# A change to a kernel

A Trainium2 kernel in Tile. Each change is traced through the code before it is run; then its result is given, and at the end why.

## The inputs

From the reference program:

~~~python
D_MODEL = 1024
BATCH = 1
SEQ = 1024
DEPTH = 2
GRID_W = 64
ROPE_THETA = 10000.0
Q_BLOCK = 128
EPS = 1e-6
GQA_HEADS = 8
GQA_KV_HEADS = 2
GQA_GROUP = GQA_HEADS // GQA_KV_HEADS
GQA_HEAD_DIM = D_MODEL // 16
GQA_Q_W = GQA_HEADS * GQA_HEAD_DIM
GQA_KV_W = GQA_KV_HEADS * GQA_HEAD_DIM
MLA_HEADS = 8
MLA_NOPE_DIM = D_MODEL // 16
MLA_ROPE_DIM = D_MODEL // 32
MLA_V_DIM = D_MODEL // 16
MLA_QK_DIM = MLA_NOPE_DIM + MLA_ROPE_DIM
MLA_Q_RANK = (3 * D_MODEL) // 8
MLA_KV_RANK = D_MODEL // 4
MLA_OUT_W = MLA_HEADS * MLA_V_DIM
D_FF = 4 * D_MODEL
SPLIT_SIZES = (GQA_Q_W, GQA_KV_W, GQA_KV_W, MLA_Q_RANK, MLA_KV_RANK, MLA_ROPE_DIM, 2 * D_MODEL)
IN_W = sum(SPLIT_SIZES)
SPLIT_POINTS = [int(v) for v in np.cumsum(SPLIT_SIZES)[:-1]]
kernel_name = "hybrid_gqa_mla_sandwich_encoder"
_drawn_inputs = setup_inputs
def setup_inputs(seed: int = 0) -> dict:
    key = jax.random.key(seed)
    ks = jax.random.split(key, 20)
    f32 = jnp.float32
    def w(k, fan_in, fan_out):
        return jax.random.normal(k, (DEPTH, fan_in, fan_out), f32) * fan_in ** -0.5
    def gain(k, n):
        return 1.0 + 0.05 * jax.random.normal(k, (DEPTH, n), f32)
    return {
        "x": jax.random.normal(ks[0], (BATCH, SEQ, D_MODEL), f32),
        "w_in": w(ks[1], D_MODEL, IN_W),
        "b_gate": 0.1 * jax.random.normal(ks[2], (DEPTH, 2 * D_MODEL), f32),
        "q_norm_g": gain(ks[3], GQA_HEAD_DIM),
        "k_norm_g": gain(ks[4], GQA_HEAD_DIM),
        "q_a_norm_g": gain(ks[5], MLA_Q_RANK),
        "kv_a_norm_g": gain(ks[6], MLA_KV_RANK),
        "w_q_up": w(ks[7], MLA_Q_RANK, MLA_HEADS * MLA_QK_DIM),
        "w_kv_up": w(ks[8], MLA_KV_RANK, MLA_HEADS * (MLA_NOPE_DIM + MLA_V_DIM)),
        "w_branch_a": w(ks[9], GQA_Q_W, D_MODEL),
        "w_branch_b": w(ks[10], MLA_OUT_W, D_MODEL),
        "w_o": w(ks[11], D_MODEL, D_MODEL),
        "w_ffn_up": w(ks[12], D_MODEL, D_FF),
        "w_ffn_down": w(ks[13], D_FF, D_MODEL),
        "pre_mix_g": gain(ks[14], D_MODEL),
        "post_mix_g": gain(ks[15], D_MODEL),
        "pre_ffn_g": gain(ks[16], D_MODEL),
        "post_ffn_g": gain(ks[17], D_MODEL),
    }
def setup_inputs(seed=0):
    import zlib
    import numpy as np
    out = dict(_drawn_inputs(seed))
    spreads = {}
    factors = {'k_norm_g': 2.802, 'q_a_norm_g': 4.168}
    for name, (base, spread) in spreads.items():
        noise = np.random.default_rng([zlib.crc32(name.encode()), seed]).standard_normal(out[name].shape)
        drawn = base * np.exp(spread * noise) if base else spread * noise
        out[name] = __import__('jax').numpy.asarray(drawn.astype(out[name].dtype))
    for name, factor in factors.items():
        out[name] = (out[name] * factor).astype(out[name].dtype)
    return out
~~~

## The kernel

This version passes the check below. Parts that the changes do not touch are left out, as marked.

~~~python
import math
from contextlib import ExitStack
import concourse.bass as bass
import concourse.tile as tile
from concourse import mybir
from concourse.masks import make_identity
from concourse._compat import with_exitstack
F16 = mybir.dt.float16
F32 = mybir.dt.float32
I32 = mybir.dt.int32
AF = mybir.ActivationFunctionType
ALU = mybir.AluOpType
# ... lines 13 to 15 left out
EPS = 1e-6
TC_ARGS = dict(schedule_with_timeline_sim=True)
PSC = 16384.0
ENGINES = {mybir.EngineType.PE, mybir.EngineType.DVE, mybir.EngineType.Activation, mybir.EngineType.Pool}
# ... lines 20 to 22 left out
NST = 2
# ... lines 24 to 36 left out
):
    nc = tc.nc
    V, S, G, TE, SY = nc.vector, nc.scalar, nc.gpsimd, nc.tensor, nc.sync
    depth = w_in.shape[0]
    D = 1024
    sb = ctx.enter_context(tc.tile_pool(name="sb", bufs=1))
# ... lines 43 to 48 left out
    def mt(shape, dt=F16):
        return sb.tile(shape, dt, tag="m", name=nm("m"), bufs=NM)
    def ptt(shape, dt=F16):
        return sb.tile(shape, dt, tag="pt", name=nm("pt"), bufs=NPT)
    def wt(shape, dt=F16):
        return sb.tile(shape, dt, tag="w", name=nm("w"), bufs=NW)
    def wk(shape=(128, 1024), dt=F32):
        return sb.tile(list(shape), dt, tag="p", name=nm("p"), bufs=NP)
    def gt(shape, dt=F32):
        return sb.tile(shape, dt, tag="g", name=nm("g"), bufs=NG)
    def sm(n=1, dt=F32):
        if n <= 4:
            return sb.tile([128, 4], dt, tag="sm", name=nm("sm"), bufs=28)[:, :n]
        return sb.tile([128, 16], dt, tag="sm16", name=nm("sm16"), bufs=7)[:, :n]
    def sc(n=1):
        assert n <= 4
        return sb.tile([128, 4], F32, tag="sc", name=nm("sc"), bufs=8)[:, :n]
    def lay(n):
        return sb.tile([128, 4], F32, tag="lay", name=nm("lay"), bufs=32)[:, :n]
    def psA(cols=1024):
        return ps.tile([128, 1024], F32, tag="A", name=nm("A"), bufs=2)[:, :cols]
    def psB():
        return ps.tile([128, 4, 128], F32, tag="B", name=nm("B"), bufs=4)
# ... lines 72 to 80 left out
    SY.dma_start(out=cosb, in_=cos_b.rearrange("(b p) d -> p b d", p=128))
    SY.dma_start(out=sinb, in_=sin_b.rearrange("(b p) d -> p b d", p=128))
    def ts(o, i, s1, op0, s2=None, op1=None, e=V):
        if op1 is None:
            e.tensor_scalar(out=o, in0=i, scalar1=s1, scalar2=None, op0=op0)
        else:
            e.tensor_scalar(out=o, in0=i, scalar1=s1, scalar2=s2, op0=op0, op1=op1)
    def tt(o, a, b, op, e=V):
        e.tensor_tensor(out=o, in0=a, in1=b, op=op)
    def mul(o, a, b, e=V):
        tt(o, a, b, ALU.mult, e)
    def sub(o, a, b, e=V):
        tt(o, a, b, ALU.subtract, e)
    def add(o, a, b, e=V):
        tt(o, a, b, ALU.add, e)
    def stt(o, a, s, b, op0, op1):
        V.scalar_tensor_tensor(out=o, in0=a, scalar=s, in1=b, op0=op0, op1=op1)
    def act(o, i, f=AF.Copy, **k):
        S.activation(o, i, f, **k)
# ... lines 100 to 106 left out
    def rsqrt(v, n, scale=None):
        u = sm(n, I32)
        ts(u, v.bitcast(I32), -0.5, ALU.mult, float(0x5F1FFFF9), ALU.add)
        y = u.bitcast(F32)
        def yyv(y):
            h = sm(n)
            if n == 1:
                stt(h, y, v, y, ALU.mult, ALU.mult)
            else:
                mul(h, y, y)
                mul(h, h, v)
            return h
        c, y1 = sm(n), sm(n)
        ts(c, yyv(y), -0.703952253, ALU.mult, 0.703952253 * 2.38924456, ALU.add)
        mul(y1, y, c)
        h = yyv(y1)
        p, y2 = sm(n), sm(n)
        ts(p, h, 0.375, ALU.mult, -1.25, ALU.add)
        if n == 1:
            ts(p, p, h, ALU.mult, 1.875, ALU.add)
        else:
            mul(p, p, h)
            ts(p, p, 1.875, ALU.add)
        if scale is None:
            mul(y2, y1, p)
        else:
            stt(y2, p, scale, y1, ALU.mult, ALU.mult)
        return y2
    def bcast(ap, n):
        return ap.to_broadcast([128, n])
    def wprep_steps(blocks, alloc, res, cut=1):
        nb = len(blocks)
        hs, ls, parts = [], [], []
# ... lines 140 to 143 left out
        for b in blocks:
            _, nk, n = b.shape
            sts.append(sb.tile([128, 2048], F32, tag="st", name=nm("st"), bufs=NST)[:, : nk * n])
            SY.dma_start(out=sts[-1].rearrange("p (k n) -> p k n", n=n), in_=b)
        yield 1
        for b, st in zip(blocks, sts):
            _, nk, n = b.shape
# ... lines 151 to 153 left out
            for j in range(cut):
                p = slice(j * m, j * m + m)
                i = len(parts)
                parts.append((st[:, p], flat(h)[:, p], flat(lo)[:, p]))
                act(parts[i][1], parts[i][0], AF.Square, accum_out=fs[:, i : i + 1])
                yield 1
        f1 = fs
        if nb * cut > 1:
            f1 = sm()
            V.tensor_reduce(out=f1, in_=fs, axis=AX.X, op=ALU.add)
            yield 1
            yield 1
        pd = psB()[:, 0, :]
        TE.matmul(pd[:, 0:1], ones, f1, start=True, stop=True)
        f2, s, inv = lay(1), lay(1), lay(1)
        V.tensor_copy(out=f2, in_=pd[:, 0:1])
        pow2(f2, 1, s, inv)
        res += [hs, ls, inv, f2]
        yield 1
        for i in range(len(parts) + 1):
            if i < len(parts):
                st, h, _ = parts[i]
                if cut > PC:
                    ts(h, st, s, ALU.mult, 1.0, ALU.mult, G)
                else:
                    act(h, st, AF.Copy, scale=s)
            if i:
                st, h, lo = parts[i - 1]
                stt(lo, st, s, h, ALU.mult, ALU.subtract)
            yield 1
    def wprep(blocks, alloc):
        res = []
        for _ in wprep_steps(blocks, alloc, res):
            pass
        return res
    def load_gain(gd, n, alloc=mt):
        g = alloc([128, n], F32)
        SY.dma_start(out=g, in_=gd.unsqueeze(0).broadcast_to([128, n]))
        return g
    def gain_b2(g, n, k):
        m, b = sm(), lay(1)
        V.tensor_reduce(out=m, in_=g, axis=AX.X, op=ALU.max, apply_absolute_value=True)
        mul(b, m, m)
        ts(b, b, float(k), ALU.mult)
        return b
    def transposes(src, n, w=128):
        tp = psB()
        for i in range(n):
            TE.transpose(tp[:w, i, :], src[:, i * w : (i + 1) * w], ident)
        return tp
    def utiles():
        return {(kh, th, hl): mt([128, 4, 512]) for th in range(2) for kh in range(2) for hl in range(2)}
    def rstd(srcs, k):
        n = len(srcs)
        ss, v = sm(n), sm(n)
        for i, src in enumerate(srcs):
            act(gt([128, 1024], F16), src, AF.Square, accum_out=ss[:, i : i + 1])
        ts(v, ss, 1.0 / k, ALU.mult, EPS, ALU.add)
        return rsqrt(v, n)
    def prenorm(tb0, xts, uns, g, su, U, now=True):
        n = len(xts)
        rs = sm(n)
        ts(rs, rstd(xts, D), su, ALU.mult)
        for i in range(n):
            tb = tb0 + i
            stt(uns[i], xts[i], rs[:, i : i + 1], g, ALU.mult, ALU.mult)
            if now:
                feature_major(tb, uns[i], U)
    def feature_major(tb, un, U):
        th, c0 = tb // 4, (tb % 4) * 128
        for kh in range(2):
            tp = transposes(un[:, kh * 512 : (kh + 1) * 512], 4)
            h = U[kh, th, 0][:, :, c0 : c0 + 128]
            act(h, tp)
            sub(U[kh, th, 1][:, :, c0 : c0 + 128], tp, h)
    def postnorm(tb0, srcs, g, xsrc, xdst, e):
        xts = []
        for i in range(len(srcs)):
            xt = wk()
            SY.dma_start(out=xt, in_=xsrc[(tb0 + i) * 128 : (tb0 + i + 1) * 128, :])
            xts.append(xt)
        r = rstd(srcs, D)
        for i, t in enumerate(srcs):
            stt(t, t, r[:, i : i + 1], g, ALU.mult, ALU.mult)
            add(t, t, xts[i], e)
            SY.dma_start(out=xdst[(tb0 + i) * 128 : (tb0 + i + 1) * 128, :], in_=t)
        return xts
    def kview(w, k0, nk, c0, n):
        return w[k0 * 128 : (k0 + nk) * 128, c0 : c0 + n].rearrange("(k p) n -> p k n", p=128)
    def mm3(o, lh, ll, rh, rl, first, last):
        TE.matmul(o, lh, rh, start=first, stop=False)
        TE.matmul(o, lh, rl, start=False, stop=False)
        TE.matmul(o, ll, rh, start=False, stop=last)
# ... lines 247 to 256 stand in the diff
        SY.dma_start(out=g2[:, 1, :], in_=k_norm_g[l].unsqueeze(0).broadcast_to([128, 64]))
        cs = mt([128, 2, 8, 64], F32)
        SY.dma_start(out=cs[:, 0], in_=cos_a.rearrange("(b p) d -> p b d", p=128))
        SY.dma_start(out=cs[:, 1], in_=sin_a.rearrange("(b p) d -> p b d", p=128))
        tabs = []
        sk, iqk = lay(1), lay(1)
        b2gq, b2gk = (gain_b2(g2[:, i, :], 64, k) for i, k in enumerate((1, 64)))
        pow2(b2gk, 1, sk, iqk)
        ts(g2[:, 1, :], g2[:, 1, :], sk, ALU.mult)
        for i in range(2):
            tb_ = mt([128, 2, 8, 64], F32)
            mul(tb_[:, 0], cs[:, 0], g2[:, i, :].unsqueeze(1).to_broadcast([128, 8, 64]))
            o = tb_[:, 1].rearrange("p b (a h d) -> p b a h d", a=2, h=2)
            s_ = cs[:, 1].rearrange("p b (a h d) -> p b a h d", a=2, h=2)
            gg = g2[:, i, :].rearrange("p (a h d) -> p a h d", a=2, h=2)
            for h in range(2):
                mul(o[:, :, :, h, :], s_[:, :, :, h, :], gg[:, :, 1 - h, :].unsqueeze(1).to_broadcast([128, 8, 2, 16]))
            tabs.append(tb_)
        U0 = [[U[k // 4, th, 0] for k in range(8)] for th in range(2)]
        U1 = [[U[k // 4, th, 1] for k in range(8)] for th in range(2)]
        def proj(pa, tb, wh, wl):
            th, c0 = tb // 4, (tb % 4) * 128
            for k in range(8):
                mm3(pa, U0[th][k][:, k % 4, c0 : c0 + 128], U1[th][k][:, k % 4, c0 : c0 + 128],
                    wh(k), wl(k), k == 0, k == 7)
        def rope_a(z, b_, tab, tbs, nh):
            q6 = z.rearrange("p t (h a e d) -> p t h a e d", h=nh, a=2, e=2)
            b6 = b_.rearrange("p t (h a e d) -> p t h a e d", h=nh, a=2, e=2)
            n = tbs.stop - tbs.start
            sn = tab[:, 1, tbs, :].rearrange("p t (a e d) -> p t a e d", a=2, e=2)
            for a in range(2):
                for e in range(2):
                    mul(b6[:, :, :, a, e, :], q6[:, :, :, a, 1 - e, :],
                        sn[:, :, a, e, :].unsqueeze(2).to_broadcast([128, n, nh, 16]), G)
            q4 = z.rearrange("p t (h d) -> p t h d", d=64)
            mul(q4, q4, tab[:, 0, tbs, :].unsqueeze(2).to_broadcast([128, n, nh, 64]))
        def twice(z, b_, nh):
            qd = gt([128, nh, 2, 64])
            z, b_ = (t.rearrange("p (h d) -> p h d", d=64) for t in (z, b_))
# ... lines 296 to 302 stand in the diff
        KHH, KLL = mt([128, 2, 1024]), mt([128, 2, 1024])
        VA = mt([128, 2, 8, 128])
        ivA = lay(1)
        c, b2, sv, cv = sc(), sm(), sc(), sc()
        mul(c, winv, su_inv)
        mul(b2, f2, b2u)
# ... lines 309 to 315 stand in the diff
                proj(pa, tb, lambda k: wkvh[:, k, :], lambda k: wkvl[:, k, :])
# ... lines 317 to 322 stand in the diff
            ss, v = sm(8), sm(8)
            V.tensor_reduce(out=ss, in_=b_.rearrange("p t (h d) -> p (t h) d", d=64), axis=AX.X, op=ALU.add)
            ts(v, ss, 1.0 / 64, ALU.mult, EPS, ALU.add)
            r = rsqrt(v, 8)
            q3 = z.rearrange("p t (h d) -> p (t h) d", d=64)
            mul(q3, q3, r.unsqueeze(2).to_broadcast([128, 8, 64]))
            rope_a(z, b_, tabs[1], slice(th * 4, th * 4 + 4), 2)
            for t in range(4):
                tb = th * 4 + t
                tp = transposes(twice(z[:, t], b_[:, t], 2), 2)
                o = KHH[:, :, tb * 128 : (tb + 1) * 128]
                act(o, tp[:, :2, :])
# ... lines 335 to 343 stand in the diff
        b2cq, b2ck = gain_b2(gqk[:, :384], 384, 384), gain_b2(gqk[:, 384:], 256, 256)
        qh, ql, qinv, f2q = wq
        kh_, kl_, kinv, f2kr = wkv
        b2kr, icq, ick = lay(1), lay(1), lay(1)
        c2, cs2, b2, s = sc(2), sc(2), sm(2), sm(2)
        mul(b2kr, f2kr, b2u)
        for i, (g_, f2, inv, ic, k) in enumerate(((b2cq, f2q, qinv, icq, 384), (b2ck, f2kr, kinv, ick, 256))):
            mul(b2[:, i : i + 1], f2, b2u)
            mul(b2[:, i : i + 1], b2[:, i : i + 1], g_)
            ts(b2[:, i : i + 1], b2[:, i : i + 1], 1.0 / k, ALU.mult)
            pow2(b2[:, i : i + 1], 1, s[:, i : i + 1], ic)
            mul(c2[:, i : i + 1], inv, su_inv)
        mul(cs2, c2, s)
        CQ = {(th, hl): mt([128, 3, 512]) for th in range(2) for hl in range(2)}
        CK = [mt([128, 2, 1024]) for hl in range(2)]
        kro = sb.tile([128, 8, 32], F32, tag="kro", name=nm("kro"))
        ssc = sm(16)
        for tb in range(8):
            th, c0 = tb // 4, (tb % 4) * 128
            pa = psA()
            proj(pa[:, :384], tb, lambda k: qh[k // 4][:, k % 4, :], lambda k: ql[k // 4][:, k % 4, :])
            proj(pa[:, 512:800], tb, lambda k: kh_[k // 4][:, k % 4, :], lambda k: kl_[k // 4][:, k % 4, :])
            cn = wk()
            stt(cn[:, :384], pa[:, :384], cs2[:, 0:1], gqk[:, :384], ALU.mult, ALU.mult)
            stt(cn[:, 384:640], pa[:, 512:768], cs2[:, 1:2], gqk[:, 384:], ALU.mult, ALU.mult)
            act(cn[:, 640:672], pa[:, 768:800], AF.Copy, scale=c2[:, 1:2])
            sq = gt([128, 1024], F16)
            act(sq[:, :384], pa[:, :384], AF.Square, scale=c2[:, 0:1], accum_out=ssc[:, tb : tb + 1])
            act(sq[:, 384:640], pa[:, 512:768], AF.Square, scale=c2[:, 1:2], accum_out=ssc[:, 8 + tb : 9 + tb])
            rope_b(kro[:, tb, :].unsqueeze(1), cn[:, 640:672].unsqueeze(1), cn[:, 672:704].unsqueeze(1), tb, 1, G)
            for o0, n, dst in ((0, 3, [CQ[th, hl][:, :, c0 : c0 + 128] for hl in range(2)]),
                               (384, 2, [CK[hl][:, :, tb * 128 : (tb + 1) * 128] for hl in range(2)])):
                tp = transposes(cn[:, o0 : o0 + n * 128], n)
                act(dst[0], tp[:, :n, :])
                sub(dst[1], tp[:, :n, :], dst[0])
        vc = sm(16)
        ts(vc[:, :8], ssc[:, :8], 1.0 / 384, ALU.mult, EPS, ALU.add)
        ts(vc[:, 8:], ssc[:, 8:], 1.0 / 256, ALU.mult, EPS, ALU.add)
        rc = sb.tile([128, 16], F32, tag="rc", name=nm("rc"))
        rsc = sb.tile([128, 4, 8], F32, tag="rsc", name=nm("rsc"))
        V.tensor_copy(out=rc, in_=rsqrt(vc, 16))
# ... lines 385 to 391 stand in the diff
                mul(b2, f2, b2u)
                mul(b2, b2, b2gq)
                pow2(b2, 1, s, iq)
                c, cz, kp = lay(1), lay(1), lay(1)
                mul(c, inv, su_inv)
                mul(cz, c, s)
                mul(kp, iq, iqk)
                ts(kp, kp, 0.125, ALU.mult)
                q_c[cb] = c, cz, kp
            pa = psB().rearrange("p a b -> p (a b)")[:, :256]
            proj(pa, tb, lambda k: wh[:, k, :], lambda k: wl[:, k, :])
            q_live[cb, tb] = pa
        def q_evac(cb, tb):
            pa = q_live[cb, tb]
            c, cz, _ = q_c[cb]
            if tb % 4 == 0:
                q_ss[cb, tb // 4] = sm(16)
            zz = gt([128, 2, 1, 256])
            z, b_ = zz[:, 0], zz[:, 1]
            act(b_[:, 0, :], pa, AF.Square, scale=c)
            act(z[:, 0, :], pa, AF.Copy, scale=cz)
            V.tensor_reduce(out=q_ss[cb, tb // 4][:, (tb % 4) * 4 : (tb % 4) * 4 + 4],
                            in_=b_[:, 0, :].rearrange("p (h d) -> p h d", d=64), axis=AX.X, op=ALU.add)
            rope_a(z, b_, tabs[0], slice(tb, tb + 1), 4)
            q_live[cb, tb] = twice(z[:, 0], b_[:, 0], 4)
        def q_trans(cb, tb):
            c0 = (tb % 4) * 128
            tp = transposes(q_live.pop((cb, tb)), 4)
            o = Q[cb, tb // 4][:, :, c0 : c0 + 128]
            act(o, tp)
            sub(o[64:128], tp[64:128], o[64:128])
        def q_kappa(cb, th):
            v = sm(16)
            ts(v, q_ss.pop((cb, th)), 1.0 / 64, ALU.mult, EPS, ALU.add)
            r = rsqrt(v, 16)
            ts(kq[:, cb, th, :, 0], r, q_c[cb][2], ALU.mult)
            ts(kq[:, cb, th, :, 1], kq[:, cb, th, :, 0], -1.0, ALU.mult)
# ... lines 429 to 436 left out
        bg = gt([16, 128])
        SY.dma_start(out=bg, in_=b_gate[l].rearrange("(n p) -> n p", p=128))
        pd = psD()
        TE.transpose(pd[:, :16], bg, ident[:16, :16])
        nbg = sb.tile([128, 16], F32, tag="nbg", name=nm("nbg"), bufs=1)
        V.tensor_copy(out=nbg, in_=pd[:, :16])
# ... lines 443 to 445 left out
        def gate_matmuls(n):
            for _ in range(n):
                g, i = divmod(gate_pos[0], 24)
                nb, n2, th = g // 4, g // 2 % 2, g % 2
                wh, wl = wg[nb][0][0], wg[nb][1][0]
# ... lines 451 to 453 left out
                lw = (wh, wh, wl)[v][:, k, n2 * 128 : (n2 + 1) * 128]
                TE.matmul(gate_live[g], lw, U[k // 4, th, (0, 1, 0)[v]][:, k % 4, :], start=(i == 0), stop=(i == 23))
                gate_pos[0] += 1
        gate_scale = {}
        def gate_out(g):
            nb, n, th = g // 4, g // 2, g % 2
            if nb not in gate_scale:
                gate_scale[nb] = lay(1)
                mul(gate_scale[nb], wg[nb][2], su_inv)
            e = gt([128, 512])
            act(e, gate_live.pop(g), AF.Identity, scale=gate_scale[nb], bias=nbg[:, n : n + 1])
            SY.dma_start(out=gates_d[l][n, :, th * 512 : (th + 1) * 512], in_=e)
        def gate_weights(nb):
            wg.append([])
            yield from in_weights(1440 + nb * 256, wg[nb], GCUT)
        def qkA(h, qb):
            def f(o):
                st = Q[h // 4, qb // 4][:, h % 4, (qb % 4) * 128 : (qb % 4 + 1) * 128]
                for n in range(2):
                    oo = o[:, n * 512 : (n + 1) * 512]
                    TE.matmul(oo, st, KHH[:, h // 4, n * 512 : (n + 1) * 512], start=True, stop=False)
                    TE.matmul(oo, st, KLL[:, h // 4, n * 512 : (n + 1) * 512], start=False, stop=True)
# ... lines 476 to 487 left out
        def mla_weights():
# ... lines 489 to 491 left out
            b2, b3 = sm(), sm()
# ... lines 493 to 502 left out
        def mla_qweights(i):
# ... lines 504 to 506 left out
            b2, s, iq, cq = sm(), lay(1), lay(1), lay(1)
# ... lines 508 to 516 left out
        def prep_mm(pr, tb):
# ... lines 518 to 523 left out
            pd = psD()
# ... lines 525 to 531 left out
        def prep_evac(pr, tb):
# ... lines 533 to 535 left out
            pd = prep[pr, tb]
# ... lines 537 to 539 left out
            kv = pd[:, 192:448].rearrange("p (i d) -> p i d", d=128)
# ... lines 541 to 560 left out
        YA = [[mt([128, 2, 1024]) for hl in range(2)] for i in range(2)]
        YB = []
# ... lines 563 to 568 left out
        units, live, PTs, av, pend = [], {}, {}, [], []
# ... lines 570 to 579 left out
        def expo(u):
            pa, nb = live[u]
            P, su = wk(), sm()
            act(P, pa, AF.Exp, scale=units[u][1][:, 0:1], bias=nb, accum_out=su)
            live[u] = (P, su)
        def norm(u):
            P, su = live[u]
# ... lines 587 to 590 left out
        def trans(u):
            P = live.pop(u)
# ... lines 593 to 633 left out
        with tc.manual_schedule(engines=ENGINES):
# ... lines 635 to 692 left out
    def rope_b(o, r, tmp, tb, nh, e_=V):
# ... lines 694 to 702 left out
    def mid_weights(l, hold):
        ws, wo = [[], []], [[]]
        hold["mid"] = (ws, wo)
        return [lambda cut, w=w, r=r: wprep_steps([kview(w[l], 2 * i, 2, 0, 1024) for i in range(2)], mt, r, cut)
                for w, r in ((w_branch_a, ws[0]), (w_branch_b, ws[1]))] + [lambda cut: wo_weights(l, 0, wo[0], cut)]
    def wo_weights(l, n, res, cut=1):
        return wprep_steps([kview(w_o[l], 4 * i, 4, n * 512, 512) for i in range(2)], (wt, ptt)[n], res, cut)
    def branches(l, YA, ivA, YB, ivB, mw):
        wo = mw[1]
        wo.append([])
        for _ in wo_weights(l, 1, wo[1]):
            pass
        ws = []
        for (h, lo, inv, _), iv in zip(mw[0], (ivA, ivB)):
# ... lines 717 to 719 left out
        res = []
        for th in range(2):
            mf = [mt([128, 2, 512], F32) for _ in range(4)]
            ms = sm(8)
            for n in range(8):
# ... lines 725 to 729 left out
                for i, Y in ((0, YA), (1, YB)):
                    wh, wl, c = ws[i]
                    for k in range(4):
                        mm3(pa[:, i * 512 : (i + 1) * 512],
                            wh[k // 2][:, k % 2, n * 128 : (n + 1) * 128], wl[k // 2][:, k % 2, n * 128 : (n + 1) * 128],
                            Y[k // 2][0][:, k % 2, th * 512 : (th + 1) * 512],
                            Y[k // 2][1][:, k % 2, th * 512 : (th + 1) * 512], k == 0, k == 3)
                for i in range(2):
                    stt(gab[:, i, :], pa[:, i * 512 : (i + 1) * 512], ws[i][2], gab[:, i, :], ALU.mult, ALU.mult)
                o = mf[n // 2][:, n % 2, :]
                add(o, gab[:, 0, :], gab[:, 1, :])
                act(gab[:, 0, :], o, AF.Square, accum_out=ms[:, n : n + 1])
            f1 = sm()
            V.tensor_reduce(out=f1, in_=ms, axis=AX.X, op=ALU.add)
            pd = psB()[:, 0, :]
            TE.matmul(pd[:, 0:1], ones, f1, start=True, stop=True)
            b2, s, inv = sm(), lay(1), lay(1)
            V.tensor_copy(out=b2, in_=pd[:, 0:1])
            pow2(b2, 1, s, inv)
            M = {(kh, hl): mt([128, 4, 512]) for kh in range(2) for hl in range(2)}
            for n in range(8):
                o = mf[n // 2][:, n % 2, :]
                h = M[n // 4, 0][:, n % 4, :]
                act(h, o, AF.Copy, scale=s)
                stt(M[n // 4, 1][:, n % 4, :], o, s, h, ALU.mult, ALU.subtract)
            res.append((M, inv))
        return res, wo
    def out_proj(l, res, wo, g_post, xsrc, g_pre, su, U, others, after):
        pas, mos, xs, ss, v = {}, {}, {}, {}, {}
        def product(i):
            tb, n = divmod(i, 2)
            M, _ = res[tb // 4]
            c0 = (tb % 4) * 128
            if n == 0:
                pas[tb] = psA()
            h, lo, _, _ = wo[n]
# ... lines 766 to 769 left out
        def square(src, o):
            act(gt([128, 1024], F16), src, AF.Square, accum_out=o)
        def evac(tb):
            if tb % 2 == 0:
                ss[tb // 2] = sm(2)
            mos[tb], c, pa = wk(), sm(2), pas.pop(tb)
            for n in range(2):
                mul(c[:, n : n + 1], res[tb // 4][1], wo[n][2])
                act(mos[tb][:, n * 512 : (n + 1) * 512], pa[:, n * 512 : (n + 1) * 512], AF.Copy, scale=c[:, n : n + 1])
            square(mos[tb], ss[tb // 2][:, tb % 2 : tb % 2 + 1])
        def load(tb):
            xs[tb] = wk()
            SY.dma_start(out=xs[tb], in_=xsrc[tb * 128 : (tb + 1) * 128, :])
        with tc.manual_schedule(engines=ENGINES):
            load(0), load(1)
            for p in range(5):
                a, b = 2 * p - 2, 2 * p - 1
                nxt = [lambda i=i: product(4 * p + i) if p < 4 else after(i) for i in range(4)]
                nxt[0]()
                if p:
                    evac(b)
                    m = sm(2)
                    ts(m, ss[p - 1], 1.0 / D, ALU.mult, EPS, ALU.add)
                    r = rsqrt(m, 2)
                    s2 = sm(2)
                    for i, tb in enumerate((a, b)):
                        stt(mos[tb], mos[tb], r[:, i : i + 1], g_post, ALU.mult, ALU.mult)
                        add(mos[tb], mos[tb], xs[tb], (G, V)[i])
                        SY.dma_start(out=x1[l][tb * 128 : (tb + 1) * 128, :], in_=mos[tb])
                    for i, tb in ((1, b), (0, a)):
                        square(mos[tb], s2[:, i : i + 1])
                next(others, 0)
                nxt[1]()
                if p:
                    next(others, 0)
                    m = sm(2)
                    ts(m, s2, 1.0 / D, ALU.mult, EPS, ALU.add)
                    r = rsqrt(m, 2, su)
                    for i, tb in enumerate((a, b)):
                        stt(xs[tb], mos[tb], r[:, i : i + 1], g_pre, ALU.mult, ALU.mult)
                nxt[2]()
                if p < 4:
                    evac(2 * p)
                next(others, 0)
                if p:
                    feature_major(a, xs[a], U)
                    feature_major(b, xs[b], U)
                    if p < 4:
                        load(2 * p), load(2 * p + 1)
                nxt[3]()
                if p == 0:
# ... lines 821 to 835 stand in the diff
                for (a, r) in ((0, 0), (0, 1), (1, 0)):
                    lw = (wh, wl)[a][:, k, f * 128 : (f + 1) * 128]
                    for i, th in enumerate(ths):
                        TE.matmul(pa[:, i * 512 : (i + 1) * 512], lw, U[k // 4, th, r][:, k % 4, :],
                                  start=(k == 0 and a == 0 and r == 0), stop=(k == 7 and a == 1))
        def up_scale(wu, b):
            c = lay(1)
            mul(c, wu[b][2], su_inv)
            return c
        def relu2(h, pa, c, o):
            act(h, pa, AF.Relu, scale=c)
            act(h, h, AF.Square, accum_out=o)
        def up_first(i, th=0):
            b, f = divmod(i, 2)
            if th == 0 and i == 0:
                st[0] = [], sm(8), [up_scale(wup0, 0)]
            hf, hs, cs = st[0]
            if th == 0 and i == 2:
                cs.append(up_scale(wup0, 1))
            if th == 0:
# ... lines 856 to 863 stand in the diff
            for b in range(2):
                c = up_scale(wu, b)
# ... lines 866 to 930 stand in the diff
        s, inv = lay(1), lay(1)
        pow2(b2, 1, s, inv)
# ... lines 933 to 982 stand in the diff
        'pre_mix_g', 'post_mix_g', 'pre_ffn_g', 'post_ffn_g']
def _rope_tables(seq, rot, grid_w=64, theta=10000.0):
    import numpy as np
    rows = seq // grid_w
    row = np.repeat(np.arange(rows, dtype=np.float32), grid_w)
    col = np.tile(np.arange(grid_w, dtype=np.float32), rows)
    half = rot // 2
    inv = np.float32(theta) ** (-np.arange(0, half, 2, dtype=np.float32) / np.float32(half))
    ar = row[:, None] * inv[None, :].astype(np.float32)
    ac = col[:, None] * inv[None, :].astype(np.float32)
    ang = np.concatenate([ar, ar, ac, ac], axis=-1).astype(np.float32)
    sign = np.concatenate([-np.ones(half // 2), np.ones(half // 2)] * 2).astype(np.float32)
    return np.cos(ang).astype(np.float32), (np.sin(ang) * sign).astype(np.float32)
def kernel(**inputs):
    import numpy as _np
    import concourse.bacc as _bacc
    import concourse.tile as _tile
    from concourse import mybir as _mybir
    from concourse.bass_utils import run_bass_kernel_spmd as _run
    nc = _bacc.Bacc("TRN2", target_bir_lowering=False, num_devices=1)
    arrays, args = {}, []
    def put(name, a):
        arrays[f"in_{name}_dram"] = a
        args.append(nc.dram_tensor(f"in_{name}_dram", a.shape, _mybir.dt.from_np(a.dtype), kind="ExternalInput").ap())
# ... lines 1007 to 1009 left out
    cb, sb_ = _rope_tables(1024, 32)
    for name, a in (("cos_a", ca), ("sin_a", sa), ("cos_b", cb), ("sin_b", sb_)):
# ... lines 1012 to 1017 left out
~~~

## The check

Each version is built for the chip and then run in the instruction-level simulator with its race detector on. The run must end, and the outputs must be finite and agree with the reference within bounds. A version can fail by a data race, a semaphore race, a deadlock, NaN or inf, wrong values, a read of memory that it has not written, or a refusal by the build. The simulator fills memory that was never written with NaN and refuses most reads of bytes that still belong to an earlier tile. Tile gives a tile its slot at its first write; tiles of one tag take their slots in the order in which the code first writes them, while other ready work may be reordered; a deadlock over slots is found when the kernel is built.

## Change 1, to the kernel above

~~~diff
--- before.py
+++ after.py
@@ -247,10 +247,9 @@
     x1 = [dr.tile([1024, D], F32, tag=f"x1{i}", name=f"x1{i}") for i in range(depth)]
     x2 = [dr.tile([1024, D], F32, tag=f"x2{i}", name=f"x2{i}") for i in range(depth - 1)] + [out]
     gates_d = [dr.tile([16, 128, 1024], F32, tag=f"gd{i}", name=f"gd{i}") for i in range(depth)]
-    def mix_weights(l):
-        w = [[], []]
-        return w, [wprep_steps([kview(w_in[l], 0, 8, c, 256)], wt, r) for c, r in zip((512, 0), w)]
-    def mixer(l, U, su_inv, b2u, w1, wnext):
+    def kv_weights(l, res):
+        return wprep_steps([kview(w_in[l], 0, 8, 512, 256)], ptt, res)
+    def mixer(l, U, su_inv, b2u, wkv_, late, wnext):
         wi = w_in[l]
         g2 = mt([128, 2, 64], F32)
         SY.dma_start(out=g2[:, 0, :], in_=q_norm_g[l].unsqueeze(0).broadcast_to([128, 64]))
@@ -296,7 +295,7 @@
             add(qd[:, :, 0, :], z, b_)
             add(qd[:, :, 1, :], z, b_, G)
             return qd.rearrange("p h e d -> p (h e d)")
-        (wkvh,), (wkvl,), winv, f2 = w1[0]
+        (wkvh,), (wkvl,), winv, f2 = wkv_
         wq, wkv = [], []
         steps_q = wprep_steps([kview(wi, 4 * i, 4, 768, 384) for i in range(2)], ptt, wq)
         steps_kv = wprep_steps([kview(wi, 4 * i, 4, 1152, 288) for i in range(2)], mt, wkv)
@@ -309,7 +308,7 @@
         pow2(b2, 1, sv, ivA)
         mul(cv, c, sv)
         for th in range(2):
-            z, b_ = wk([128, 4, 128]), wk([128, 4, 128])
+            z, b_ = gt([128, 4, 128]), gt([128, 4, 128])
             for t in range(4):
                 tb = th * 4 + t
                 pa = psA(256)
@@ -317,6 +316,8 @@
                 act(z[:, t, :], pa[:, :128], AF.Copy, scale=c)
                 act(VA[:, 0, tb, :], pa[:, 128:256], AF.Copy, scale=cv)
                 stt(VA[:, 1, tb, :], pa[:, 128:256], cv, VA[:, 0, tb, :], ALU.mult, ALU.subtract)
+            if th == 0:
+                late()
             for _ in (steps_q, steps_kv)[th]:
                 pass
             act(b_, z, AF.Square)
@@ -335,9 +336,10 @@
                 sub(KLL[:, :, tb * 128 : (tb + 1) * 128], tp[:, :2, :], o)
         def in_weights(c, res, cut=1):
             return wprep_steps([kview(wi, 0, 8, c, 256)], wt, res, cut)
-        w1.append([])
-        for _ in in_weights(256, w1[2]):
-            pass
+        w1 = [[], []]
+        for i in range(2):
+            for _ in in_weights(i * 256, w1[i]):
+                pass
         gqk = mt([128, 640], F32)
         SY.dma_start(out=gqk[:, :384], in_=q_a_norm_g[l].unsqueeze(0).broadcast_to([128, 384]))
         SY.dma_start(out=gqk[:, 384:], in_=kv_a_norm_g[l].unsqueeze(0).broadcast_to([128, 256]))
@@ -385,7 +387,7 @@
         Q, wg, q_live, q_c, q_ss = {}, [], {}, {}, {}
         kq = sb.tile([128, 2, 2, 16, 2], F32, tag="kq", name=nm("kq"))
         def q_mm(cb, tb):
-            (wh,), (wl,), inv, f2 = w1[1 + cb]
+            (wh,), (wl,), inv, f2 = w1[cb]
             if tb == 0:
                 Q[cb, 0], Q[cb, 1] = mt([128, 4, 512]), mt([128, 4, 512])
                 b2, s, iq = sm(), sm(), lay(1)
@@ -821,15 +823,25 @@
                     next(others, 0)
             for _ in others:
                 pass
-    def up_weights(l, ch, b, alloc):
-        return wprep([kview(w_ffn_up[l], 0, 8, ch * 512 + b * 256, 256)], alloc)
-    def down_weights(l, ch):
-        return wprep([kview(w_ffn_down[l], ch * 4 + 2 * i, 2, 0, 1024) for i in range(2)], ptt)
-    def ffn(l, U, su_inv, wup0, wnext, tail):
+    def ffn(l, U, su_inv, wup0, nxt):
         NCH = 8
-        acc = [None] * 8
-        st = {}
-        wup, wdn = {}, {}
+        acc, st, wup, wdn, work = {}, {}, {}, {}, []
+        def adv(n=1):
+            for _ in range(n):
+                while work and next(work[0], 0) == 0:
+                    work.pop(0)
+        def drain():
+            while work:
+                adv()
+        def up_weights(ch, b, alloc):
+            r = []
+            wup.setdefault(ch, {})[b] = r
+            return wprep_steps([kview(w_ffn_up[l], 0, 8, ch * 512 + b * 256, 256)], alloc, r)
+        def down_weights(ch, allocs):
+            wdn[ch] = []
+            it = iter(allocs)
+            return wprep_steps([kview(w_ffn_down[l], ch * 4 + 2 * i, 2, 0, 1024) for i in range(2)],
+                               lambda shape: next(it)(shape), wdn[ch])
         def up_mm(wu, b, f, pa, ths):
             (wh,), (wl,) = wu[b][:2]
             for k in range(8):
@@ -856,8 +868,9 @@
                 hf.append(mt([128, 1024], F32))
             pa = psC()
             up_mm(wup0, b, f, pa, (th,))
+            adv(3)
             relu2(hf[i][:, th * 512 : (th + 1) * 512], pa, cs[b], hs[:, th * 4 + i : th * 4 + i + 1])
-        def up(ch):
+        def up(ch, n):
             wu = wup.pop(ch)
             hf, hs = [], lay(4)
             st[ch] = hf, hs
@@ -866,65 +879,176 @@
                 for f in range(2):
                     pa = psA()
                     up_mm(wu, b, f, pa, (0, 1))
+                    adv(n)
                     h = mt([128, 1024], F32)
                     relu2(h, pa, c, hs[:, b * 2 + f : b * 2 + f + 1])
                     hf.append(h)
-                if ch < NCH - 1:
-                    wup.setdefault(ch + 1, []).append(up_weights(l, ch + 1, b, wt))
-        def split(ch):
-            hf, hs = st[ch][:2]
-            h2 = sm(hs.shape[1])
+            drain()
+        def hidden_norm(ch):
+            hs = st[ch][1]
+            h2, f1 = sm(hs.shape[1]), sm()
             mul(h2, hs, hs)
-            f1, b2, s, inv = sm(), sm(), lay(1), lay(1)
             V.tensor_reduce(out=f1, in_=h2, axis=AX.X, op=ALU.add)
-            pd = psB()[:, 0, :]
+            return f1
+        def hidden_scale(f1, s, inv):
+            pd, b2 = psB()[:, 0, :], sm()
             TE.matmul(pd[:, 0:1], ones, f1, start=True, stop=True)
             V.tensor_copy(out=b2, in_=pd[:, 0:1])
             pow2(b2, 1, s, inv)
+        def halves(ch, s):
+            hf = st[ch][0]
             HT = [[mt([128, 2, 1024]) for hl in range(2)] for i in range(2)]
-            for i in range(4):
-                o = HT[i // 2][0][:, i % 2, :]
-                act(o, hf[i], AF.Copy, scale=s)
-                stt(HT[i // 2][1][:, i % 2, :], hf[i], s, o, ALU.mult, ALU.subtract)
-            st[ch] = (HT, inv)
-        def down(ch):
-            HT, hinv = st.pop(ch)
-            wh, wl, winv, _ = wdn.pop(ch)
-            if ch == NCH - 1:
-                wnext()
-            c = sc()
-            mul(c, winv, hinv)
+            for i in range(5):
+                if i < 4:
+                    act(HT[i // 2][0][:, i % 2, :], hf[i], AF.Copy, scale=s)
+                if i:
+                    j = i - 1
+                    stt(HT[j // 2][1][:, j % 2, :], hf[j], s, HT[j // 2][0][:, j % 2, :], ALU.mult, ALU.subtract)
+                yield 1
+            st[ch] = HT
+        def split(ch):
+            s, inv = lay(1), lay(1)
+            f1 = hidden_norm(ch)
+            yield 1
+            hidden_scale(f1, s, inv)
+            yield 1
+            yield from halves(ch, s)
+            c = lay(1)
+            mul(c, wdn[ch][2], inv)
+            wdn[ch].append(c)
+        def split_last(w7):
+            f1 = [hidden_norm(ch) for ch in (6, 7)]
+            yield 1
+            c = lay(2)
+            for i, ch in enumerate((6, 7)):
+                inv = sm()
+                hidden_scale(f1[i], None, inv)
+                mul(c[:, i : i + 1], wdn[ch][2], inv)
+            yield 1
+            cm, rc = lay(1), sm()
+            tt(cm, c[:, 0:1], c[:, 1:2], ALU.max)
+            ts(rc.bitcast(I32), cm.bitcast(I32), -1.0, ALU.mult, 254.0 * 8388608.0, ALU.add)
+            wdn[6].append(cm)
+            ss = [lay(1), lay(1)]
+            for i, ch in enumerate((6, 7)):
+                mul(ss[i], wdn[ch][2], rc)
+            yield 1
+            yield from halves(6, ss[0])
+            yield from w7
+            yield from halves(7, ss[1])
+        def last_work():
+            yield from down_weights(6, (ptt, ptt, mt, mt))
+            w7 = down_weights(7, (wt, wt, wt, wt))
+            for _ in w7:
+                yield 1
+                if wdn[7]:
+                    break
+            yield from split_last(w7)
+        def down_mm(ch, tb, pa, first, last):
+            wh, wl = wdn[ch][:2]
+            for k in range(4):
+                hh, hl = (st[ch][k // 2][e][:, k % 2, tb * 128 : (tb + 1) * 128] for e in range(2))
+                for (a, r) in ((hh, wh), (hh, wl), (hl, wh)):
+                    for n in range(2):
+                        TE.matmul(pa[:, n * 512 : (n + 1) * 512], a, r[k // 2][:, k % 2, n * 512 : (n + 1) * 512],
+                                  start=(first and k == 0 and a is hh and r is wh), stop=(last and k == 3 and a is hl))
+        def down(ch, n):
             for tb in range(8):
                 pa = psA()
-                for k in range(4):
-                    hh, hl = (HT[k // 2][e][:, k % 2, tb * 128 : (tb + 1) * 128] for e in range(2))
-                    for (a, r) in ((hh, wh), (hh, wl), (hl, wh)):
-                        for n in range(2):
-                            TE.matmul(pa[:, n * 512 : (n + 1) * 512], a, r[k // 2][:, k % 2, n * 512 : (n + 1) * 512],
-                                      start=(k == 0 and a is hh and r is wh), stop=(k == 3 and a is hl))
+                down_mm(ch, tb, pa, True, True)
+                adv(n)
                 if ch == 0:
                     acc[tb] = mt([128, 1024], F32)
-                    ts(acc[tb], pa, c, ALU.mult)
+                    ts(acc[tb], pa, wdn[ch][4], ALU.mult)
                 else:
-                    stt(acc[tb], pa, c, acc[tb], ALU.mult, ALU.add)
-                if ch < NCH - 1 and tb == 1:
-                    split(ch + 1)
-                if ch == NCH - 1 and tb % 2:
-                    tail(tb - 1, acc[tb - 1 : tb + 1])
-            if ch < NCH - 1:
-                wdn[ch + 1] = down_weights(l, ch + 1)
+                    stt(acc[tb], pa, wdn[ch][4], acc[tb], ALU.mult, ALU.add)
+            drain()
+            del st[ch], wdn[ch]
+        xs, ss, s2 = {}, {}, {}
+        lastl = nxt is None
+        def square(src, o):
+            act(gt([128, 1024], F16), src, AF.Square, accum_out=o)
+        def post(tbs):
+            n = len(tbs)
+            m = sm(n)
+            ts(m, ss[tbs[0]], 1.0 / D, ALU.mult, EPS, ALU.add)
+            r = rsqrt(m, n)
+            s2[tbs[0]] = sm(n)
+            for i, tb in enumerate(tbs):
+                stt(acc[tb], acc[tb], r[:, i : i + 1], g_post, ALU.mult, ALU.mult)
+                add(acc[tb], acc[tb], xs[tb], V if i or tb == 7 else G)
+                SY.dma_start(out=x2[l][tb * 128 : (tb + 1) * 128, :], in_=acc[tb])
+            if not lastl:
+                for i, tb in reversed(list(enumerate(tbs))):
+                    square(acc[tb], s2[tbs[0]][:, i : i + 1])
+        def pre(tbs):
+            if lastl:
+                return
+            n = len(tbs)
+            m = sm(n)
+            ts(m, s2[tbs[0]], 1.0 / D, ALU.mult, EPS, ALU.add)
+            r = rsqrt(m, n, nxt["su"])
+            for i, tb in enumerate(tbs):
+                stt(xs[tb], acc[tb], r[:, i : i + 1], nxt["g"], ALU.mult, ALU.mult)
+        def turn(tb):
+            if not lastl:
+                feature_major(tb, xs[tb], nxt["U"])
         def run():
-            for i in range(4):
-                up_first(i, 1)
-                if i % 2:
-                    wup.setdefault(1, []).append(up_weights(l, 1, i // 2, wt))
-            wdn[0] = down_weights(l, 0)
-            split(0)
-            for ch in range(1, NCH):
-                up(ch)
-                down(ch - 1)
-            down(NCH - 1)
-        return up_first, run
+            nonlocal g_post
+            with tc.manual_schedule(engines=ENGINES):
+                work.extend([up_weights(1, b, wt) for b in range(2)])
+                for i in range(4):
+                    up_first(i, 1)
+                drain()
+                work.extend([down_weights(0, (ptt,) * 4), split(0)])
+                up(1, 5)
+                for ch in range(1, 6):
+                    if ch < 5:
+                        work.extend([up_weights(ch + 1, b, wt) for b in range(2)])
+                    else:
+                        work.extend([up_weights(6, b, wt) for b in range(2)])
+                    down(ch - 1, 2)
+                    if ch < 5:
+                        work.extend([down_weights(ch, (ptt,) * 4), split(ch)])
+                        up(ch + 1, 5)
+                work.extend([up_weights(7, 0, mt), up_weights(7, 1, wt)])
+                up(6, 3)
+                work.extend([down_weights(5, (ptt,) * 4), split(5)])
+                up(7, 5)
+                work.append(last_work())
+                down(5, 4)
+                g_post = load_gain(post_ffn_g[l], D)
+                if not lastl:
+                    work.append(nxt["start"]())
+                for tb in range(8):
+                    if tb > 3:
+                        turn(tb - 4)
+                    pa = psA()
+                    for ch in (6, 7):
+                        down_mm(ch, tb, pa, ch == 6, ch == 7)
+                    adv()
+                    if lastl:
+                        if tb:
+                            post([tb - 1])
+                    elif tb > 1:
+                        (post, pre)[tb % 2]([tb // 2 * 2 - 2, tb // 2 * 2 - 1])
+                    xs[tb] = wk()
+                    SY.dma_start(out=xs[tb], in_=x1[l][tb * 128 : (tb + 1) * 128, :])
+                    stt(acc[tb], pa, wdn[6][4], acc[tb], ALU.mult, ALU.add)
+                    i = 0 if lastl else tb % 2
+                    if i == 0:
+                        ss[tb] = sm(1 if lastl else 2)
+                    square(acc[tb], ss[tb - i][:, i : i + 1])
+                drain()
+                if lastl:
+                    post([7])
+                else:
+                    post([6, 7]), pre([6, 7])
+        def late():
+            for tb in range(4, 8):
+                turn(tb)
+        g_post = None
+        return up_first, run, late
     def gain_scale(gd):
         g = load_gain(gd, D)
         b2 = gain_b2(g, D, D)
@@ -933,50 +1057,46 @@
         return g, b2, s, inv
     g, b2u, su, su_inv = gain_scale(pre_mix_g[0])
     U = utiles()
-    w1, w1s = mix_weights(0)
-    for t4 in range(2):
+    def first_norm(t4):
         xts = []
         for tb in range(t4 * 4, t4 * 4 + 4):
             xt = wk()
             SY.dma_start(out=xt, in_=x[0, tb * 128 : (tb + 1) * 128, :])
             xts.append(xt)
-        next(w1s[t4])
-        prenorm(t4 * 4, xts, xts, g, su, U)
-        for _ in w1s[t4]:
-            pass
+        return lambda: prenorm(t4 * 4, xts, xts, g, su, U)
+    w1 = []
+    kv = kv_weights(0, w1)
+    start = first_norm(0)
+    next(kv)
+    start()
+    for _ in kv:
+        pass
+    def late():
+        first_norm(1)()
     xcur = x[0]
     for l in range(depth):
-        hold = {}
-        YA, ivA, YB, ivB = mixer(l, U, su_inv, b2u, w1, mid_weights(l, hold))
+        hold, wup0 = {}, [[], []]
+        YA, ivA, YB, ivB = mixer(l, U, su_inv, b2u, w1, late, mid_weights(l, hold))
         res, wo = branches(l, YA, ivA, YB, ivB, hold["mid"])
         gp, _, sf, sf_inv = gain_scale(pre_ffn_g[l])
         gm = load_gain(post_mix_g[l], D)
         Uf = utiles()
-        wup0 = [[], []]
         def up0(l=l, w=wup0):
             for b in range(2):
                 yield from wprep_steps([kview(w_ffn_up[l], 0, 8, b * 256, 256)], mt, w[b])
-        last = l == depth - 1
-        nxt = {}
-        def ffn_next(l=l, last=last, hold=hold, nxt=nxt):
-            hold["gpost"] = load_gain(post_ffn_g[l], D)
-            if not last:
-                hold["w1"], w1s = mix_weights(l + 1)
-                for w in w1s:
-                    for _ in w:
-                        pass
-                hold["gain"] = gain_scale(pre_mix_g[l + 1])
-                nxt.update(utiles())
-        def tail(tb, a, l=l, last=last, hold=hold, nxt=nxt):
-            uns = postnorm(tb, a, hold["gpost"], x1[l], x2[l], G if tb < 6 else V)
-            if not last:
-                prenorm(tb, a, uns, hold["gain"][0], hold["gain"][2], nxt)
-        up_first, run_ffn = ffn(l, Uf, sf_inv, wup0, ffn_next, tail)
+        nxt = None
+        if l < depth - 1:
+            nxt = {}
+            def start(l=l, nxt=nxt):
+                nxt["g"], nxt["b2"], nxt["su"], nxt["inv"] = gain_scale(pre_mix_g[l + 1])
+                nxt["U"], nxt["w1"] = utiles(), []
+                yield from kv_weights(l + 1, nxt["w1"])
+            nxt["start"] = start
+        up_first, run, late = ffn(l, Uf, sf_inv, wup0, nxt)
         out_proj(l, res, wo, gm, xcur, gp, sf, Uf, up0(), up_first)
-        run_ffn()
-        if not last:
-            U, w1 = nxt, hold["w1"]
-            _, b2u, su, su_inv = hold["gain"]
+        run()
+        if nxt:
+            U, w1, b2u, su_inv = nxt["U"], nxt["w1"], nxt["b2"], nxt["inv"]
         xcur = x2[l]
 _INS = ['x', 'w_in', 'b_gate', 'q_norm_g', 'k_norm_g', 'q_a_norm_g', 'kv_a_norm_g',
         'w_q_up', 'w_kv_up', 'w_branch_a', 'w_branch_b', 'w_o', 'w_ffn_up', 'w_ffn_down',
~~~

### Trace

1. Hunks in order.
   - `kv_weights` replaces `mix_weights`. The KV weights move from tag "w" to "pt", and the `mixer` signature gains `late`.
   - `wkv_` is unpacked as one result list.
   - `z, b_` move from tag "p" to tag "g".
   - `late()` is called after the th=0 projections.
   - `w1` is now prepared inside `mixer` for columns 0 and 256, and `q_mm` indexes `w1[cb]`.
   - `ffn` is rewritten with a `work` list of generators, `manual_schedule`, chunks 6 and 7 joined in one PSUM group, and the norms pipelined. Tags touched include m, w, pt, p, g, st, lay, sm, A and B.
   - The driver uses `first_norm`, `late`, and a `start` generator for the next layer.

2. Is the column mapping kept? Formerly `zip((512, 0), w)` gave w1[0]=KV and w1[1]=column 0, and `in_weights(256, w1[2])` in `mixer` gave w1[2]=column 256, the last two read as `w1[1 + cb]`. Now `in_weights(i * 256, w1[i])` is read by `w1[cb]`, so columns 0 and 256 keep their heads. `(wkvh,), (wkvl,), winv, f2 = wkv_` needs four entries, and `res += [hs, ls, inv, f2]` supplies them for one block.

3. Are the th=1 halves of U written before they are read? `proj` for t=0..3 at th=0 reads only `U0[0]` and `U1[0]`. `late()` follows in the code, and then th=1 reads `U0[1]`. In layer 0, `late` runs `first_norm(1)()`, which prenorms tb 4..7 into `U[kh, 1, *]`. In layer 1 the name `late` was rebound by `up_first, run, late = ffn(...)` of layer 0, so `turn(4..7)` writes nxt["U"], which is the `U` passed in. Both cover all of th=1.

4. Tag "g": z is [128,4,128] F32 = 2048 bytes, the same as the existing `gt([128, 1024], F16)` and `zz`. The slot does not grow. NG is in a left-out line. The tiles held are z, b_ and short-lived ones, outside the manual schedule.

5. The `work` machinery. `adv` does `next(work[0], 0) == 0`. Every generator yields 1, so 0 means exhausted and popped. With `work` empty, `adv(3)` in `up_first` during `out_proj` does nothing.
   - First trip: `up_weights(1, b, wt)` fills wup[1][0] and wup[1][1], `drain()` finishes them, and `up(1, 5)` pops them.
   - Then down_weights(0) and split(0) run in list order, so `wdn[ch][2]` exists when split multiplies it. `wdn[ch].append(c)` makes index 4.
   - `up(1)` drains, so `down(0)` reads `wdn[0][4]` and `st[0]` = HT after both are set.
   - Middle trip ch=4: down(3) with the chunk-5 weights, then up(5) with split(4).
   - Last trip ch=5: both branches name chunk 6; down(4) runs with no up. Then up(6), split(5) with up(7), and last_work with down(5). Every chunk 0..7 is upped once, 0..5 go down, and 6 and 7 go down jointly.

6. Do the waits form a cycle under the fixed engine order? In `down`, PE gets the tb product, then the work's `pd` matmul, then the tb+1 product in the other A slot. DVE gets the work operations, then the evacuation. The tb+1 product needs no evacuation later than the tb-1 one, so no loop closes. In `down`, B tiles are each consumed right after being produced.

7. Slots under the same order. Tag "pt" peaks in down(5): four tiles from chunk 5 and two from `(ptt, ptt, mt, mt)`, six in all. `mixer` also wants six (KV 2, steps_q 4). NPT is left out.
   Tag "m" in up(7): U 8, acc 8, hf5 4, hf6 4 make 24. Two mt weight tiles for b=0 and hf7 0..1 come to 28, and the weights are done after the second call. down_weights(5) takes 9 advances and split starts at the tenth, so `halves` falls in call 3 on a base of 26. HT tiles come one at a time, and each `stt` frees an hf, so the peak stays 28.
   In the joint loop: acc 8, HT 8, chunk-6 weights 2, two gains and the 4 tiles of the new U that `turn(0)` to `turn(3)` write are 24. The earlier code held U 8, acc 8, HT 4, hf 4 and new HT 4, also 28. No excess shows over that figure, with NM unseen.

8. Tag "w": up(6) holds four while `up_weights(7, 1, wt)` wants two. At three advances per call its first write comes at the seventh, in call 3, after b=0's two products. Chunk 7's four `wt` down tiles follow up(7). Four suffice, as `wo_weights(l, 0, ...)` already needs. For "st", chunk 6's generator ends before chunk 7's starts, and w7, paused by the `break`, holds both staging tiles while no other generator asks.

9. Is the joined scale correct? c_i = winv_i·hinv_i and cm = max. `rc` is computed as bits 254·2^23 − bits(cm). For a power of two both terms are multiples of 2^23 and exact in fp32, the width the VectorE page gives for its arithmetic, so rc = 1/cm. Then ss_i = winv_i/cm, and hidden·ss_i times W/winv_i is hidden·W/cm for both chunks. Multiplying by `wdn[6][4]`, which is cm, restores it. ss_i equals the normal scale times c_i/cm ≤ 1, so fp16 cannot overflow more than before.

10. `hidden_scale(f1[i], None, inv)` passes None as pow2's `s`. Does pow2 accept it? Its body lies in lines 100 to 106, which are left out, and every printed earlier call gives a tile. This stays undecided.

11. The PSUM group over chunks 6 and 7. `start` is true only at ch 6, k=0, hh·wh, once for each n, and n=0 and n=1 are separate 512-column banks. `stop` is true at ch 7, k=3, hl. The PSUM page of the Trainium skill says `first_mm` clears the bank's bits and later matmuls add. One clear per bank is what stands here, and `adv` writes only other tiles.

12. The pipelined norms, non-last layer. tb=2 runs post([0,1]), tb=3 pre([0,1]), tb=4 turn(0) and post([2,3]), tb=5 turn(1) and pre([2,3]), tb=7 turn(3) and pre([4,5]). After the loop come post and pre of [6,7]. `ss[tb - i]` is written for both columns before the pair's post, and s2 before its pre. nxt["g"], nxt["su"] and nxt["U"] are set at the first `adv()` at tb=0. `rsqrt(m, n, nxt["su"])` equals the former rstd times su. Last layer: post([tb-1]) with one column each, then post([7]). `nonlocal g_post` binds to `g_post = None` in `ffn`, and run loads it before the first post.

13. Tag "p": xs[0..3] are four; turn(0) precedes the write of xs[4]. The last four wait for the next mixer's `late()`, before which no printed line takes a "p" tile, because z and b_ left it. In layer 0 four xts are already taken at once. That closes the riskiest lifetime.

14. Weighing: no printed line fails. The unseen pow2 with None and the unseen slot counts are the remaining exposures. The riskiest new access is `turn` in `late()` reading xs[4..7] a layer later, closed by pre([4,5]), pre([6,7]) and the move of z, b_ to `gt`. The forecast is that this version passes.

Verdict before the run: it passes the check (chance of passing: 72 in 100).

### Result

The version passed the check.

## Why change 1 passed

A near version deadlocked:

~~~text
DeadlockException: Deadlock detected!
Tile st_139_679 (needed by I-680, InstDMACopy from kernel.py::147) is waiting for a slot of tag 'st' of pool 'sb' (bufs=2); all of that tag's slots are held by st_103_477, st_104_479.
Tile p_79_383 (needed by I-384, InstDMACopy from kernel.py::1064) is waiting for a slot of tag 'p' of pool 'sb' (bufs=4); all of that tag's slots are held by p_70_263, p_76_377, p_77_379, p_78_381.
If the tiles on a line above must be live at the same time, raise bufs= for their tag or give some of them another tag.
  line 1134, in kernel: with _tile.TileContext(nc, **TC_ARGS) as tc:
~~~

From that version to this one:

~~~diff
--- before.py
+++ after.py
@@ -309,5 +309,5 @@
         mul(cv, c, sv)
         for th in range(2):
-            z, b_ = wk([128, 4, 128]), wk([128, 4, 128])
+            z, b_ = gt([128, 4, 128]), gt([128, 4, 128])
             for t in range(4):
                 tb = th * 4 + t
~~~

The place that could most easily break is tag "p" around `late()`. In layer 0, `late()` runs `first_norm(1)()`. That call loads four `wk()` tiles, and `prenorm` takes `rstd(xts, D)` over all four before it normalises any of them.

In the near version `z` of th=0 is also a `wk` tile. It is first written by `act(z[:, t, :], ...)` before `late()` and still read after it by `act(b_, z, AF.Square)`. `b_` has no write yet, so by the language rule that a slot is given at first write it holds none.

The message fits: bufs=4, held by p_70_263 (likely `z`) and p_76_377, p_77_379, p_78_381 (likely three of the loaded tiles). The fourth load, p_79_383, waits. `z` is freed only by work behind `late()`, and the loaded tiles only once the fourth arrives. The st_139_679 wait is likely a knock-on; the message does not say.

With `z, b_ = gt([128, 4, 128]), gt([128, 4, 128])` the four loads have "p" to themselves. The same line keeps `z` and `b_` out of the "p" slots that xs[4..7] hold in the next layer until `turn` in the rebound `late`. Tile found this while building, so nothing reached a chip.

The trace in hindsight. Step 13 decided it, with step 4: four tiles at once in tag "p" and `z`, `b_` gone from it. The near run confirms that four is the limit.

Step 7 is false where it says the earlier code "held U 8, acc 8, HT 4, hf 4 and new HT 4, also 28". Each `stt` there frees an hf, as step 7 itself counts for the new code. The earlier loop then needs 24 plus two new HT tiles, 26 at its peak, so 28 is a rise of two over it.

The pass settles the doubts on left-out lines: `pow2` accepts None (step 10), and NM, NPT and NG suffice (steps 4 and 7). Steps 4, 7 and 10 rested on those lines.

To carry over. When a load of several tiles of one tag is moved into the middle of a loop, count the tiles of that tag already written and still to be read there, and compare the sum with bufs.
